# Vector-engine schedule of the HGRN gate preparation inside the input-projection loop (decay differences, key complement, weight-rest splitting)

A Trainium2 kernel in raw Bass, reviewed for correctness before it was run.

## The reference

~~~python
import math
import jax
import jax.numpy as jnp
from jax import lax
import numpy as np
D_MODEL = 1024
BATCH = 1
SEQ = 256
DEPTH = 2
N_A_LAYERS = DEPTH // 2
N_B_LAYERS = DEPTH - N_A_LAYERS
N_DENSE_LAYERS = (DEPTH + 1) // 2
N_MOE_LAYERS = DEPTH // 2
HGRN_EXPAND = 128
HGRN_HEADS = D_MODEL // HGRN_EXPAND
HGRN_DK = HGRN_EXPAND
HGRN_DV = D_MODEL // HGRN_HEADS
HGRN_CHUNK = 64
SWA_HEAD_DIM = 64
SWA_Q_HEADS = D_MODEL // SWA_HEAD_DIM
SWA_KV_HEADS = 4
SWA_GROUP = SWA_Q_HEADS // SWA_KV_HEADS
WINDOW = 128
REL_BUCKETS = 32
REL_MAX_DIST = 128
D_FF_DENSE = 2816
N_EXPERTS = 8
TOP_K = 2
D_FF_EXPERT = 3584
MOE_BLOCK = 256
NORM_EPS = 1e-6
kernel_name = 'hybrid_hgrn2_swa_yoco_moe'
def rmsnorm(x, gain):
    xf = x.astype(jnp.float32)
    y = xf * lax.rsqrt(jnp.mean(xf * xf, axis=-1, keepdims=True) + NORM_EPS)
    return (y * gain.astype(jnp.float32)).astype(x.dtype)
def hgrn2_mixer(hn, w_in, lb, g_norm, w_out):
    B, S, _ = hn.shape
    nc = S // HGRN_CHUNK
    proj = hn @ w_in
    q, f_raw, i_in, o_gate = jnp.split(proj, 4, axis=-1)
    lbf = lb.astype(jnp.float32)
    f = lbf + (1.0 - lbf) * jax.nn.sigmoid(f_raw.astype(jnp.float32))
    log_f = jnp.log(f)
    k = 1.0 - f
    def to_chunks(t, d):
        return t.astype(jnp.float32).reshape(B, nc, HGRN_CHUNK, HGRN_HEADS, d).transpose(1, 0, 3, 2, 4)
    qc = to_chunks(q, HGRN_DK)
    kc = to_chunks(k, HGRN_DK)
    vc = to_chunks(i_in, HGRN_DV)
    gc = to_chunks(log_f, HGRN_DK)
    causal = jnp.tril(jnp.ones((HGRN_CHUNK, HGRN_CHUNK), dtype=bool))
    def chunk_step(state, inp):
        qt, kt, vt, gt = inp
        b = jnp.cumsum(gt, axis=2)
        rel = b[:, :, :, None, :] - b[:, :, None, :, :]
        decay = jnp.exp(jnp.where(causal[:, :, None], rel, -jnp.inf))
        scores = jnp.einsum('bhtd,bhsd,bhtsd->bhts', qt, kt, decay)
        o = scores @ vt + jnp.einsum('bhtd,bhde->bhte', qt * jnp.exp(b), state)
        b_last = b[:, :, -1:, :]
        new_state = jnp.exp(b_last[:, :, 0, :])[..., None] * state + jnp.einsum(
            'bhsd,bhse->bhde', kt * jnp.exp(b_last - b), vt)
        return new_state, o
    s0 = jnp.zeros((B, HGRN_HEADS, HGRN_DK, HGRN_DV), jnp.float32)
    _, o = lax.scan(chunk_step, s0, (qc, kc, vc, gc))
    o = o.transpose(1, 0, 3, 2, 4).reshape(B, S, HGRN_HEADS, HGRN_DV)
    o = rmsnorm(o, g_norm).reshape(B, S, HGRN_HEADS * HGRN_DV)
    o = o * jax.nn.silu(o_gate.astype(jnp.float32))
    return o.astype(hn.dtype) @ w_out
def shared_kv(h, kv_norm, kv_w, k_gain):
    B, S, _ = h.shape
    nb = S // WINDOW
    hn = rmsnorm(h, kv_norm)
    kv = hn @ kv_w
    k, v = jnp.split(kv, 2, axis=-1)
    k = rmsnorm(k.reshape(B, S, SWA_KV_HEADS, SWA_HEAD_DIM), k_gain)
    v = v.reshape(B, S, SWA_KV_HEADS, SWA_HEAD_DIM)
    def band(t):
        tp = jnp.pad(t.astype(jnp.float32), ((0, 0), (WINDOW, 0), (0, 0), (0, 0)))
        tb = tp.reshape(B, nb + 1, WINDOW, SWA_KV_HEADS, SWA_HEAD_DIM)
        return jnp.concatenate([tb[:, :-1], tb[:, 1:]], axis=2)
    return band(k), band(v)
def rel_bucket(n):
    max_exact = REL_BUCKETS // 2
    nf = jnp.maximum(n, 1).astype(jnp.float32)
    large = max_exact + (jnp.log(nf / max_exact) / math.log(REL_MAX_DIST / max_exact)
                         * (REL_BUCKETS - max_exact)).astype(jnp.int32)
    large = jnp.minimum(large, REL_BUCKETS - 1)
    return jnp.where(n < max_exact, n, large)
def swa_attention(hn, k_band, v_band, w_q, q_gain, sink, rel_bias, w_o):
    B, S, _ = hn.shape
    nb = S // WINDOW
    q = (hn @ w_q).reshape(B, S, SWA_Q_HEADS, SWA_HEAD_DIM)
    q = rmsnorm(q, q_gain)
    qb = q.astype(jnp.float32).reshape(B, nb, WINDOW, SWA_KV_HEADS, SWA_GROUP, SWA_HEAD_DIM)
    scores = jnp.einsum('bnqkgd,bnskd->bnkgqs', qb, k_band) * (SWA_HEAD_DIM ** -0.5)
    qi = jnp.arange(WINDOW)[:, None]
    kj = jnp.arange(2 * WINDOW)[None, :]
    dist = qi + WINDOW - kj
    in_win = (dist >= 0) & (dist < WINDOW)
    bias = rel_bias.astype(jnp.float32)[rel_bucket(jnp.maximum(dist, 0))]
    bias = bias.transpose(2, 0, 1).reshape(SWA_KV_HEADS, SWA_GROUP, WINDOW, 2 * WINDOW)
    first_ok = (jnp.arange(nb)[:, None] > 0) | (jnp.arange(2 * WINDOW)[None, :] >= WINDOW)
    valid = in_win[None, :, :] & first_ok[:, None, :]
    logits = jnp.where(valid[None, :, None, None], scores + bias, -jnp.inf)
    sink_l = sink.astype(jnp.float32).reshape(SWA_KV_HEADS, SWA_GROUP)[None, None, :, :, None, None]
    m = jnp.maximum(jnp.max(logits, axis=-1, keepdims=True), sink_l)
    p = jnp.exp(logits - m)
    probs = p / (jnp.sum(p, axis=-1, keepdims=True) + jnp.exp(sink_l - m))
    out = jnp.einsum('bnkgqs,bnskd->bnqkgd', probs, v_band).reshape(B, S, SWA_Q_HEADS * SWA_HEAD_DIM)
    return out.astype(hn.dtype) @ w_o
def swiglu(hn, w_gate, w_up, w_down):
    return (jax.nn.silu(hn @ w_gate) * (hn @ w_up)) @ w_down
def moe_swiglu(hn, w_router, w_gate, w_up, w_down):
    B, S, D = hn.shape
    T = B * S
    A = T * TOP_K
    xt = hn.reshape(T, D)
    logits = (xt @ w_router).astype(jnp.float32)
    top_logit, top_idx = lax.top_k(logits, TOP_K)
    gates = jax.nn.softmax(top_logit, axis=-1)
    flat_e = top_idx.reshape(A)
    flat_tok = jnp.repeat(jnp.arange(T, dtype=jnp.int32), TOP_K)
    flat_g = gates.reshape(A)
    order = jnp.argsort(flat_e, stable=True)
    s_e = flat_e[order]
    s_tok = flat_tok[order]
    s_g = flat_g[order]
    counts = jnp.bincount(flat_e, length=N_EXPERTS)
    padded = (counts + MOE_BLOCK - 1) // MOE_BLOCK * MOE_BLOCK
    pad_end = jnp.cumsum(padded)
    pad_start = pad_end - padded
    grp_start = jnp.cumsum(counts) - counts
    dest = pad_start[s_e] + jnp.arange(A) - grp_start[s_e]
    m_pad = A + N_EXPERTS * MOE_BLOCK
    n_blk = m_pad // MOE_BLOCK
    row_tok = jnp.zeros((m_pad,), jnp.int32).at[dest].set(s_tok)
    row_g = jnp.zeros((m_pad,), jnp.float32).at[dest].set(s_g)
    blk_e = jnp.minimum(jnp.searchsorted(pad_end, jnp.arange(n_blk) * MOE_BLOCK, side='right'),
                        N_EXPERTS - 1)
    xs = xt[row_tok].reshape(n_blk, MOE_BLOCK, D)
    def expert_block(args):
        xb, e = args
        hid = jax.nn.silu(xb @ w_gate[e]) * (xb @ w_up[e])
        return hid @ w_down[e]
    yb = lax.map(expert_block, (xs, blk_e)).reshape(m_pad, D)
    y = jnp.zeros((T, D), hn.dtype).at[row_tok].add(
        (yb.astype(jnp.float32) * row_g[:, None]).astype(hn.dtype))
    return y.reshape(B, S, D)
def setup_inputs(seed: int = 0) -> dict:
    key = jax.random.key(seed)
    ks = jax.random.split(key, 24)
    D = D_MODEL
    f32 = jnp.float32
    def w(k, shape, fan_in):
        return jax.random.normal(k, shape, f32) * (fan_in ** -0.5)
    def gain(k, shape):
        return 1.0 + 0.05 * jax.random.normal(k, shape, f32)
    q_width = SWA_Q_HEADS * SWA_HEAD_DIM
    kv_width = 2 * SWA_KV_HEADS * SWA_HEAD_DIM
    return {
        'x': jax.random.normal(ks[0], (BATCH, SEQ, D), f32),
        'hgrn_w_in': w(ks[1], (N_A_LAYERS, D, 4 * D), D),
        'hgrn_lb': 0.1 * jax.random.normal(ks[2], (DEPTH + 1, D), f32),
        'hgrn_gnorm': gain(ks[3], (N_A_LAYERS, HGRN_DV)),
        'hgrn_w_out': w(ks[4], (N_A_LAYERS, D, D), D),
        'swa_w_q': w(ks[5], (N_B_LAYERS, D, q_width), D),
        'swa_q_gain': gain(ks[6], (N_B_LAYERS, SWA_HEAD_DIM)),
        'swa_sink': jax.random.normal(ks[7], (N_B_LAYERS, SWA_Q_HEADS), f32),
        'swa_w_o': w(ks[8], (N_B_LAYERS, q_width, D), q_width),
        'kv_norm': gain(ks[9], (D,)),
        'kv_w': w(ks[10], (D, kv_width), D),
        'k_gain': gain(ks[11], (SWA_HEAD_DIM,)),
        'rel_bias': 0.5 * jax.random.normal(ks[12], (REL_BUCKETS, SWA_Q_HEADS), f32),
        'attn_norm': gain(ks[13], (DEPTH, D)),
        'ffn_norm': gain(ks[14], (DEPTH, D)),
        'ffn_w_gate': w(ks[15], (N_DENSE_LAYERS, D, D_FF_DENSE), D),
        'ffn_w_up': w(ks[16], (N_DENSE_LAYERS, D, D_FF_DENSE), D),
        'ffn_w_down': w(ks[17], (N_DENSE_LAYERS, D_FF_DENSE, D), D_FF_DENSE),
        'moe_router': w(ks[18], (N_MOE_LAYERS, D, N_EXPERTS), D),
        'moe_w_gate': w(ks[19], (N_MOE_LAYERS, N_EXPERTS, D, D_FF_EXPERT), D),
        'moe_w_up': w(ks[20], (N_MOE_LAYERS, N_EXPERTS, D, D_FF_EXPERT), D),
        'moe_w_down': w(ks[21], (N_MOE_LAYERS, N_EXPERTS, D_FF_EXPERT, D), D_FF_EXPERT),
    }
def reference(x, hgrn_w_in, hgrn_lb, hgrn_gnorm, hgrn_w_out, swa_w_q, swa_q_gain, swa_sink,
              swa_w_o, kv_norm, kv_w, k_gain, rel_bias, attn_norm, ffn_norm, ffn_w_gate,
              ffn_w_up, ffn_w_down, moe_router, moe_w_gate, moe_w_up, moe_w_down):
    h = x
    lb_all = jnp.cumsum(jax.nn.softmax(hgrn_lb.astype(jnp.float32), axis=0), axis=0)
    k_band = None
    v_band = None
    for l in range(DEPTH):
        hn = rmsnorm(h, attn_norm[l])
        if l < N_A_LAYERS:
            a = l
            h = h + hgrn2_mixer(hn, hgrn_w_in[a], lb_all[l], hgrn_gnorm[a], hgrn_w_out[a])
        else:
            bi = l - N_A_LAYERS
            h = h + swa_attention(hn, k_band, v_band, swa_w_q[bi], swa_q_gain[bi], swa_sink[bi],
                                  rel_bias, swa_w_o[bi])
        hn = rmsnorm(h, ffn_norm[l])
        if l % 2 == 0:
            h = h + swiglu(hn, ffn_w_gate[l // 2], ffn_w_up[l // 2], ffn_w_down[l // 2])
        else:
            h = h + moe_swiglu(hn, moe_router[l // 2], moe_w_gate[l // 2], moe_w_up[l // 2],
                               moe_w_down[l // 2])
        if l == N_A_LAYERS - 1:
            k_band, v_band = shared_kv(h, kv_norm, kv_w, k_gain)
    return h
_drawn_inputs = setup_inputs
def setup_inputs(seed=0):
    import zlib
    import numpy as np
    out = dict(_drawn_inputs(seed))
    spreads = {}
    factors = {}
    for name, (base, spread) in spreads.items():
        noise = np.random.default_rng([zlib.crc32(name.encode()), seed]).standard_normal(out[name].shape)
        drawn = base * np.exp(spread * noise) if base else spread * noise
        out[name] = jnp.asarray(drawn.astype(out[name].dtype))
    for name, factor in factors.items():
        out[name] = (out[name] * factor).astype(out[name].dtype)
    return out
~~~

## The kernel before

This version passed the check below.

Parts that the change does not touch are left out, as marked.

~~~python
import math
from contextlib import ExitStack
import numpy as np
import concourse.bass as bass
from concourse import mybir
P = 128
D = 1024
KT = D // P
T = 256
TT = T // P
HEADS, HD = 8, 128
CH = 64
NCH = T // CH
QH, KVH, AD = 16, 4, 64
GRP = QH // KVH
WIN = 128
BUCKETS, MAX_DIST = 32, 128
FF = 2816
E, FE = 8, 3584
FKT = FE // P
LOOP_SLOT = 128
EPS = 1e-6
MASKED = -1e30
CW = 2048
RAW, SPLIT = 6, 3
LEAD = 2
N_IN, N_OUT, N_FF, N_DOWN, N_K, N_Q, N_V, N_O = 16, 4, 2 * FF // 256, FF // 256, 1, 4, 1, 4
C_OUT = N_IN
C_FF = C_OUT + N_OUT
C_DOWN = C_FF + N_FF
C_KV = C_DOWN + N_DOWN
C_Q = C_KV + N_K
C_V = C_Q + N_Q
C_O = C_V + N_V
C_MOE = C_O + N_O
CAP, GRPS, GTOK = 96, 3, 32
SUPERS = ((0, 512), (2048, 384))
N_UP, N_DN = 4 * KT, FE // 256
UP_RING, DN_RING = RAW + 2, 7
MAX_ITEMS = 13
ROWS = 1408
ZERO_ROW = ROWS - 1
K_ID, K_ANTI, K_TRI, K_STRICT, K_IOTA, K_HOT, K_MASK, K_END = 0, 128, 256, 640, 768, 896, 1280, 1664
K_ZERO, K_ALL = K_END, K_END + D
# ... lines 45 to 67 left out
def build_program(nc, a, out):
    f32, f32r = mybir.dt.float32, mybir.dt.float32r
    i32, u32 = mybir.dt.int32, mybir.dt.uint32
    ALU, ACT, AX = mybir.AluOpType, mybir.ActivationFunctionType, mybir.AxisListType
    MUL, ADD, SUB = ALU.mult, ALU.add, ALU.subtract
# ... lines 73 to 98 left out
    scratch = nc.dram_tensor("bias_rows", [QH, 3 * P], f32, kind="Internal").ap()
    slot_rows = nc.dram_tensor("slot_rows", [ROWS, D], f32, kind="Internal").ap()
    x_rows = slot_rows.rearrange("r (q d) -> (r q) d", q=4)
    ctx = ExitStack()
    with ctx:
        def sb(stack, name, shape, dt=f32):
            return stack.enter_context(nc.sbuf_tensor(name, shape, dt))
        def sem(name):
            return ctx.enter_context(nc.semaphore(name))
# ... lines 108 to 226 left out
        banks = [ctx.enter_context(nc.psum_tensor(f"bank{i}", [P, 512], f32)) for i in range(8)]
# ... lines 228 to 345 left out
        LOGIT_BANKS = ([banks[2], banks[3], banks[0]], [banks[4], banks[5], banks[1]])
        OUT_BANKS = [[banks[2], banks[3]], [banks[0], banks[4]]]
        TURN_ATT = 3 + HEADS + 4 + TT + 4 + 4 * KVH
        GROUPS = ((0, 0), (0, 1), (1, 0), (1, 1))
        FRESH_1 = [banks[4], banks[5], banks[2], banks[3]]
        FRESH_2 = {(0, 0): banks[6], (0, 1): banks[7], (1, 0): banks[4], (1, 1): banks[5]}
        LO_FFN, LO_KV, LO_Q = 4, 8, 12
        END_BANKS = [banks[1], banks[2], banks[5], banks[0]]
        TURN0 = TURN_ATT
        H_MOE = 8
        RAW_TURN = {(0, 0): banks[1], (0, 1): banks[5], (1, 0): banks[6], (1, 1): banks[7]}
        LOGITS = [banks[2][:, 0:E], banks[1][:, 0:E]]
        RANKS = [banks[0][:, 0:E], banks[6][:, 0:E]]
        COUNTS = banks[2][:, 2 * E:3 * E]
# ... lines 360 to 504 left out
        def _(act):
# ... lines 506 to 573 left out
            nxt[0] = 1
            round_to(LEAD - 1)
            act.wait_ge(x_loaded[1], 16)
            norm_stats(0, [1])
# ... lines 578 to 581 left out
            for c in range(N_IN):
                round_to(c + LEAD)
                if c >= 8:
                    act.wait_ge(chunk_used, c + 1)
# ... lines 586 to 632 left out
            for b in range(FF // 256):
                g = C_FF + 2 * b
                round_to(g + LEAD)
                act.wait_ge(gate_scaled, b + 1)
                nc.scalar.activation(ff_silu[:, b % 2, :], ff_silu[:, b % 2, :], ACT.Silu).then_inc(silu_ready, 1)
                round_to(g + 1 + LEAD)
                act.wait_ge(hid_ready, b + 1)
                nc.scalar.activation(mid_hi[:, 2 * b:2 * b + 2, :], ff_hid[:, b % 2, :].rearrange("p (k t) -> p k t", k=2),
# ... lines 641 to 681 left out
                use = ta[0] + 4 * g + 3
                act.wait_ge(turned, use + 1)
                nc.scalar.activation(ht_hi[:, 2 * g:2 * g + 2, :],
                                     turn[use % 2][:, :].rearrange("p (k t) -> p k t", k=2), ACT.Copy).then_inc(turn_hi, 1)
            for g in range(KVH):
                if g >= 2:
                    att_round(g - 2)
                act.wait_ge(negm_ready, g + 1)
                pr = prs[g % 2]
                l = LOGIT_BANKS[g % 2]
                for hh in range(GRP):
                    nc.scalar.activation(pr[:, hh, :], l[0][:, P * hh:P * hh + P], ACT.Exp, bias=negm[:, g, 0, hh:hh + 1],
                                         accum_out=rsum[:, g, 0, hh:hh + 1])
                for hh in range(GRP):
                    ins = nc.scalar.activation(pr[:, 4 + 2 * hh:6 + 2 * hh, :].rearrange("p k c -> p (k c)"),
                                               l[1 + hh % 2][:, 256 * (hh // 2):256 * (hh // 2) + 256], ACT.Exp,
                                               bias=negm[:, g, 1, hh:hh + 1], accum_out=rsum[:, g, 1, hh:hh + 1])
                nc.scalar.activation(sinkd[:, g, :, :], sinkd[:, g, :, :], ACT.Exp).then_inc(exps_ready, 1)
                if g == 0:
                    act.wait_ge(chunk_used, C_V + 1)
                    for t in range(TT):
                        nc.scalar.activation(vt[:, t, :], banks[1][:, 256 * t:256 * t + 256], ACT.Copy,
                                             scale=tok_rstd[:, 2, t:t + 1]).then_inc(kv_out, 1)
            att_round(KVH - 2)
            round_to(C_O + 3)
            att_round(KVH - 1)
            ta[0] += 4 * KVH
            assert ta[0] == TURN_ATT
            round_to(C_MOE - 1)
            def rows_copy(group):
                t, half = group
                act.wait_ge(raw_turned, 2 * t + half + 1)
                nc.scalar.activation(hnT[:, 4 * half:4 * half + 4, P * t:P * t + P],
                                     RAW_TURN[group][:, :].rearrange("p (k t) -> p k t", k=4), ACT.Copy).then_inc(rows_turned_act, 1)
            norm_stats(3, [0])
            rows_copy((0, 0))
            rows_copy((0, 1))
            rows_copy((1, 0))
            norm_stats(3, [1])
            act.wait_ge(gained, 2)
            act.wait_ge(rstd_ready, 3 + TT)
            nc.scalar.activation(xs[:, 1, :], xs[:, 1, :], ACT.Copy, scale=tok_rstd[:, 3, 1:2]).then_inc(hn_ready[1], 1)
            act.wait_ge(gap_ready, 1)
            nc.scalar.activation(gate[:, :, 1:2], gate[:, :, 1:2], ACT.Exp).then_inc(gap_exp, 1)
            nc.scalar.activation(warm[:, :], eps[:, :], ACT.Silu)
            assert ta[0] == TURN0 and nxt[0] == C_MOE
            act.wait_ge(routed, 1)
            n_items = act.value_load(items[0:1, 16:17], min_val=E, max_val=MAX_ITEMS)
            with act.Fori(0, n_items) as n:
                for sup, (_, w) in enumerate(SUPERS):
                    act.wait_ge(up_used, n * N_UP + (2 * sup + 1) * KT)
                    if sup:
                        act.wait_ge(e_hid_ready, n * (2 * GRPS) + GRPS)
                    for j in range(GRPS):
                        nc.scalar.activation(e_silu[:, j, 0:w], banks[j][:, 0:w], ACT.Silu).then_inc(e_silu_ready, 1)
                act.wait_ge(dn_used, n * N_DN + N_DN)
                nc.scalar.activation(yb[:, 0:512], banks[6][0:CAP, :], ACT.Copy)
                nc.scalar.activation(yb[0:GTOK, 768:1024], banks[6][CAP:P, 0:256], ACT.Copy)
                nc.scalar.activation(yb[GTOK:2 * GTOK, 768:1024], banks[6][CAP:P, 256:512], ACT.Copy).then_inc(yb_ready, 1)
                act.wait_ge(yb_ready, n * 2 + 3)
                act.sem_inc(act_pace, 1)
                act.dma_start(slot_rows[bass.ds(n * CAP, CAP), :], yb[:, :]).then_inc(y_stored, 16)
                act.wait_ge(y_stored, n * 16 + 16)
                act.sem_inc(act_pace, 1)
        @block.vector
        def _(dve):
            own = [0]
            nxt = [0]
            td = [0]
            def then(ins):
                own[0] += 1
                ins.then_inc(dve_own, 1)
                dve.wait_ge(dve_own, own[0])
            def rest_chunk(c, slot_raw, slot):
                dve.wait_ge(hi_ready, c + 1)
                nc.vector.tensor_tensor(w_lo[:, slot, :], raw[:, slot_raw, :], plain(w_hi[:, slot, :]), SUB).then_inc(split_ready, 1)
            def rest_to(c_last):
                while nxt[0] <= c_last:
                    c = nxt[0]
                    rest_chunk(c, c % RAW, c % SPLIT)
                    nxt[0] += 1
            def fresh_rest(hi, lo, gain_at, lo_at, group):
                t, half = group
                dve.wait_ge(fresh_hi, lo_at + 2 * t + half + 1)
                for k in range(4):
                    kt = 4 * half + k
                    ins = nc.vector.scalar_tensor_tensor(
                        out=lo[:, kt, P * t:P * t + P], in0=FRESH_2[group][:, P * k:P * k + P],
                        scalar=cols[:, gain_at + kt:gain_at + kt + 1], in1=plain(hi[:, kt, P * t:P * t + P]), op0=MUL, op1=SUB)
                ins.then_inc(fresh_lo, 1)
            def copy_row(i):
                dve.wait_ge(row_full, i + 1)
                nc.vector.tensor_copy(rstd_row[:, :], banks[5][:, 0:T]).then_inc(row_ready, 1)
            def turn_rest(hi, lo):
                for u in range(4):
                    dve.wait_ge(turn_hi, rounded[0] + 1)
                    bank = turn[td[0] % 2]
                    nc.vector.tensor_tensor(lo[:, 2 * u:2 * u + 2, :], bank[:, :].rearrange("p (k t) -> p k t", k=2),
                                            plain(hi[:, 2 * u:2 * u + 2, :]), SUB).then_inc(turn_free, 1)
                    td[0] += 1
                    rounded[0] += 1
            def turn_copy(dst, part=None):
                dve.wait_ge(turned, td[0] + 1)
                src = turn[td[0] % 2][:, :] if part is None else turn[td[0] % 2][:, 0:part]
                if len(dst.shape) == 3:
                    src = src.rearrange("p (a b) -> p a b", a=dst.shape[1])
                nc.vector.tensor_copy(dst, src).then_inc(turn_free, 1)
                td[0] += 1
            def add_part(c, done, group, bank, scale):
                t, half = group
                if group == (1, 1):
                    dve.wait_ge(chunk_used, c + 1)
                else:
                    dve.wait_ge(part_done, done + 2 * t + half + 1)
                part = h[:, t, 512 * half:512 * half + 512]
                if scale is None:
                    nc.vector.tensor_tensor(part, part, bank[:, :], ADD).then_inc(h_part, 1)
                else:
                    nc.vector.scalar_tensor_tensor(out=part, in0=bank[:, :], scalar=scale, in1=part, op0=MUL, op1=ADD).then_inc(h_part, 1)
            rounded = [0]
            nc.vector.memset(eT[:, 0, 0:P], 0.0).then_inc(blank_ready, 1)
            nc.vector.memset(eps[:, :], EPS).then_inc(eps_ready, 1)
            turn_copy(cols[:, 0:16], 16)
            dve.wait_ge(turn_free, 1)
            def rest_x(pairs):
                for u in pairs:
                    dve.wait_ge(fresh_hi, u + 1)
                    for k in range(2):
                        kt = 2 * u + k
                        ins = nc.vector.scalar_tensor_tensor(
                            out=ht_lo[:, kt, :], in0=FRESH_1[u][:, T * k:T * k + T], scalar=cols[:, kt:kt + 1],
                            in1=plain(ht_hi[:, kt, :]), op0=MUL, op1=SUB)
                    ins.then_inc(fresh_lo, 1)
            half_chunk = lambda buf, part: buf[:, 0, 1024 * part:1024 * part + 1024]
            rest_x((0, 1))
            dve.wait_ge(first_hi, 1)
            nc.vector.tensor_tensor(half_chunk(w_lo, 0), half_chunk(raw, 0), plain(half_chunk(w_hi, 0)), SUB).then_inc(first_lo, 1)
            rest_x((2, 3))
            dve.wait_ge(hi_ready, 1)
            nc.vector.tensor_tensor(half_chunk(w_lo, 1), half_chunk(raw, 1), plain(half_chunk(w_hi, 1)), SUB).then_inc(split_ready, 1)
            nxt[0] = 1
            rest_to(LEAD - 1)
            turn_copy(cols[:, 16:64], 48)
            dve.wait_ge(turn_free, 2)
            l = [cols[:, 40 + 8 * i:48 + 8 * i] for i in range(3)]
            then(nc.vector.tensor_tensor(lb[:, 3, :], l[0], l[1], ALU.max))
            then(nc.vector.tensor_tensor(lb[:, 3, :], lb[:, 3, :], l[2], ALU.max))
            nc.vector.tensor_tensor(lb[:, 0:3, :], cols[:, 40:64].rearrange("p (l k) -> p l k", l=3),
                                    lb[:, 3:4, :].to_broadcast([P, 3, 8]), SUB).then_inc(lb_logit, 1)
            dve.wait_ge(lb_exp, 1)
            then(nc.vector.tensor_tensor(lb[:, 4, :], lb[:, 0, :], lb[:, 1, :], ADD))
            then(nc.vector.tensor_tensor(lb[:, 4, :], lb[:, 4, :], lb[:, 2, :], ADD))
            then(nc.vector.reciprocal(lb[:, 5, :], lb[:, 4, :]))
            then(nc.vector.tensor_tensor(lb[:, 6, :], lb[:, 0, :], lb[:, 5, :], MUL))
            then(nc.vector.tensor_scalar(lb[:, 7, :], lb[:, 6, :], -1.0, 1.0, MUL, ADD))
            def chunks(buf):
                return buf[:, :, :].rearrange("p h (c s) -> p h c s", s=CH)
            def mask_scores(hd):
                dve.wait_ge(turned, td[0] + 1)
                if hd >= 2:
                    dve.wait_ge(o_done, hd - 1)
                nc.vector.tensor_tensor(sc[:, hd % 2, :], turn[td[0] % 2][:, 0:3 * P], const[:, K_TRI:K_TRI + 3 * P],
                                        MUL).then_inc(turn_free, 1)
                td[0] += 1
            flatT = lambda buf: buf[:, :, :].rearrange("p h t -> p (h t)")
            def scale_features(c):
                dst = fT if c < 4 else qT
                i = c % 4
                dve.wait_ge(chunk_used, c + 1)
                nc.vector.tensor_tensor(dst[:, 2 * i:2 * i + 2, :], proj_bank(c)[:, :].rearrange("p (k t) -> p k t", k=2),
                                        rstd_row[:, :].unsqueeze(1).to_broadcast([P, 2, T]), MUL).then_inc(feat_free, 1)
            for c in range(N_IN):
                rest_to(c + LEAD)
                if c == 0:
                    copy_row(0)
                    dve.wait_ge(row_ready, 1)
                if c < 8:
                    scale_features(c)
                if c == 2:
                    dve.wait_ge(turned, td[0] + 1)
                    nc.vector.tensor_tensor(bias_row[:, :], turn[td[0] % 2][0:QH, 0:3 * P], const[0:QH, K_MASK:K_MASK + 3 * P],
                                            ADD).then_inc(bias_made, 1)
                    dve.wait_ge(bias_made, 1)
                    then(nc.vector.tensor_scalar(qgain[:, :], qgain[:, :], AD ** -0.5, None, MUL))
                    nc.vector.tensor_tensor(kgain[:, :], kgain[:, :], qgain[:, :], MUL).then_inc(turn_free, 1)
                    td[0] += 1
                if c < 4:
                    dve.wait_ge(f_sigmoid, c + 1)
                    for hd in (2 * c, 2 * c + 1):
                        nc.vector.tensor_scalar(fT[:, hd, :], fT[:, hd, :], lb[:, 7, hd:hd + 1], lb[:, 6, hd:hd + 1],
                                                MUL, ADD).then_inc(f_ready, 1)
                if c == 5:
                    dve.wait_ge(ln_ready, 1)
                    dve.wait_ge(keep_ready, 1)
                    for part in (slice(0, 1024), slice(1024, 2048)):
                        if part.start:
                            rest_to(c + LEAD + 1)
                        scanned = nc.vector.tensor_tensor_scan(flatT(eT)[:, part], xs[:, :, :].rearrange("p t d -> p (t d)")[:, part],
                                                               flatT(gT)[:, part], 0.0, MUL, ADD)
                    then(scanned)
                if c == 6:
                    rest_to(c + LEAD + 1)
                    then(nc.vector.tensor_copy(mid[:, :, :], chunks(eT)[:, :, :, CH // 2 - 1]))
                    then(nc.vector.tensor_copy(tot[:, :, :], chunks(eT)[:, :, :, CH - 1]))
                    nc.vector.tensor_tensor(chunks(gT), chunks(eT), mid[:, :, :].unsqueeze(3).to_broadcast([P, HEADS, NCH, CH]),
                                            SUB).then_inc(rel_ready, 1)
                    dve.wait_ge(rel_ready, 1)
                    for i in range(1, NCH):
                        if i > 1:
                            then(nc.vector.tensor_tensor(tot[:, :, i - 1], tot[:, :, i - 1], tot[:, :, i - 2], ADD))
                        then(nc.vector.tensor_tensor(mid[:, :, i], mid[:, :, i], tot[:, :, i - 1], ADD))
                    k = 0
                    for j in range(NCH - 1):
                        for i in range(j + 1, NCH):
                            ins = nc.vector.tensor_tensor(dec[:, k, :], mid[:, :, i], mid[:, :, j], SUB)
                            k += 1
                    ins.then_inc(decays, 1)
                if c == 7:
                    nc.vector.tensor_scalar(flatT(fT), flatT(fT), -1.0, 1.0, MUL, ADD)
                if c == 9:
                    dve.wait_ge(exp_ready, 1)
                    dve.wait_ge(feat_free, 8)
                    nc.vector.tensor_tensor(flatT(qT), flatT(qT), flatT(eT), MUL).then_inc(q_scaled, 1)
                if c == 11:
                    dve.wait_ge(expk_ready, 1)
                    nc.vector.tensor_tensor(flatT(fT), flatT(fT), flatT(eT), MUL)
                    dve.wait_ge(dec_ready, 1)
                    dve.wait_ge(q_scaled, 1)
                if c in (11, 12, 13):
                    j = c - 11
                    k = sum(NCH - 1 - jj for jj in range(j))
                    for i in range(j + 1, NCH):
                        ins = nc.vector.tensor_tensor(q_from[j][:, :, i - j - 1, :], chunks(qT)[:, :, i, :],
                                                      dec[:, k + i - j - 1, :].unsqueeze(2).to_broadcast([P, HEADS, CH]), MUL)
                    if c == 13:
                        ins.then_inc(hgrn_ready, 1)
                if c >= 14:
                    mask_scores(2 * (c - 14))
                    mask_scores(2 * (c - 14) + 1)
            def head_sums(n):
                b = 2 * (n % 2) + n // 2
                dve.wait_ge(sq_ready, n + 1)
                nc.vector.tensor_reduce(ssq[:, 4 * n:4 * n + 4],
                                        eT[:, 2 * b:2 * b + 2, :].rearrange("p h t -> p (h t)").rearrange("p (n e) -> p n e", e=HD),
                                        AX.X, ADD).then_inc(ssq_ready, 1)
            for hd in range(4, HEADS):
                mask_scores(hd)
                if hd in (5, 6):
                    head_sums(hd - 5)
            y = flatT(qT)
            for i in range(2):
                dve.wait_ge(root_ready, i + 1)
                part = rstd[:, 4 * TT * i:4 * TT * i + 4 * TT]
                then(nc.vector.reciprocal(part, part))
                if i == 0:
                    dve.wait_ge(og_ready, TT)
                    dve.wait_ge(o_done, HEADS)
                for hd in range(4 * i, 4 * i + 4):
                    for t in range(TT):
                        at = 4 * TT * i + 4 * t + hd % 4
                        ins = nc.vector.scalar_tensor_tensor(
                            out=y[:, D * t + HD * hd:D * t + HD * hd + HD], in0=banks[2 * t + i][:, HD * (hd % 4):HD * (hd % 4) + HD],
                            scalar=rstd[:, at:at + 1], in1=og[:, t, HD * hd:HD * hd + HD], op0=MUL, op1=MUL)
                    if hd % 2:
                        ins.then_inc(y_ready, 1)
                    if hd == 1:
                        head_sums(2)
                        head_sums(3)
            turn_rest(ht_hi, ht_lo)
            rest_to(C_FF)
            add = lambda t, half: add_part(C_FF - 1, 0, (t, half), banks[2 * t + half], None)
            rest = lambda t, half: fresh_rest(ht_hi, ht_lo, 16, LO_FFN, (t, half))
            add(0, 0)
            add(0, 1)
            add(1, 0)
            rest(0, 0)
            add(1, 1)
            rest(0, 1)
            rest(1, 0)
            rest(1, 1)
            rest_to(C_FF + 1)
            for b in range(FF // 256):
                g = C_FF + 2 * b
                rest_to(g + LEAD)
                if b == 4:
                    dve.wait_ge(router_loaded, 16)
                    nc.vector.tensor_tensor(router[:, :, :], router[:, :, :], cols[:, 24:32].unsqueeze(2).to_broadcast([P, KT, E]),
                                            MUL).then_inc(router_scaled, 1)
                if b == 0:
                    copy_row(1)
                    dve.wait_ge(row_ready, 2)
                else:
                    dve.wait_ge(hid_ready, b)
                dve.wait_ge(chunk_used, g + 1)
                nc.vector.tensor_tensor(ff_silu[:, b % 2, :].rearrange("p (k t) -> p k t", k=2),
                                        banks[2 * (b % 2)][:, :].rearrange("p (k t) -> p k t", k=2),
                                        rstd_row[:, :].unsqueeze(1).to_broadcast([P, 2, T]), MUL).then_inc(gate_scaled, 1)
                rest_to(g + 1 + LEAD)
                if b >= 1:
                    dve.wait_ge(mid_rounded, b)
                    nc.vector.tensor_tensor(mid_lo[:, 2 * b - 2:2 * b, :], ff_hid[:, (b - 1) % 2, :].rearrange("p (k t) -> p k t", k=2),
                                            plain(mid_hi[:, 2 * b - 2:2 * b, :]), SUB).then_inc(mid_split, 1)
                dve.wait_ge(silu_ready, b + 1)
                dve.wait_ge(chunk_used, g + 2)
                nc.vector.tensor_tensor(ff_hid[:, b % 2, :], ff_silu[:, b % 2, :], banks[2 * (b % 2) + 1][:, :],
                                        MUL).then_inc(hid_ready, 1)
            b = FF // 256
            dve.wait_ge(mid_rounded, b)
            nc.vector.tensor_tensor(mid_lo[:, 2 * b - 2:2 * b, :], ff_hid[:, (b - 1) % 2, :].rearrange("p (k t) -> p k t", k=2),
                                    plain(mid_hi[:, 2 * b - 2:2 * b, :]), SUB).then_inc(mid_split, 1)
            rest_to(C_KV)
            down_to = [[banks[4], banks[5]], [banks[2], banks[3]]]
            add = lambda t, half: add_part(C_KV - 1, 3, (t, half), down_to[t][half], tok_rstd[:, 1, t:t + 1])
            rest = lambda t, half: fresh_rest(kv_hi, kv_lo, 32, LO_KV, (t, half))
            add(0, 0)
            add(0, 1)
            add(1, 0)
            rest(0, 0)
            add(1, 1)
            rest(0, 1)
            rest(1, 0)
            rest(1, 1)
            rest_to(C_Q)
            for group in GROUPS:
                fresh_rest(ht_hi, ht_lo, 8, LO_Q, group)
            rest_to(C_Q + 1)
            dve.wait_ge(kv_out, 2 * TT)
            heads = lambda ap: ap.rearrange("p (n e) -> p n e", e=AD)
            kflat = kk[:, :, :].rearrange("p t c -> p (t c)")
            nc.vector.tensor_reduce(ssq[:, 0:TT * KVH], heads(ksq[:, :, :].rearrange("p t c -> p (t c)")), AX.X, ADD).then_inc(ssq_ready, 1)
            dve.wait_ge(root_ready, 3)
            then(nc.vector.reciprocal(rstd[:, 0:TT * KVH], rstd[:, 0:TT * KVH]))
            then(nc.vector.tensor_tensor(heads(kflat), heads(kflat), rstd[:, 0:TT * KVH].unsqueeze(2).to_broadcast([P, TT * KVH, AD]), MUL))
            for i in range(2):
                nc.vector.tensor_tensor(k2[:, :, :, i, :].rearrange("p t g e -> p (t g) e"), heads(kflat),
                                        kgain[:, :].unsqueeze(1).to_broadcast([P, TT * KVH, AD]), MUL).then_inc(keys_ready, 1)
            rest_to(C_Q + 3)
            def query_sums(half):
                for t in range(TT):
                    dve.wait_ge(sq_ready, 4 + TT * half + t + 1)
                    at = QH * half + 8 * t
                    nc.vector.tensor_reduce(ssq[:, at:at + 8], heads(xs[:, t, 512 * half:512 * half + 512]), AX.X, ADD).then_inc(ssq_ready, 1)
            def query_norms(half):
                dve.wait_ge(root_ready, 4 + half)
                both = rstd[:, QH * half:QH * half + QH]
                then(nc.vector.reciprocal(both, both))
                for t in range(TT):
                    at = QH * half + 8 * t
                    part = rstd[:, at:at + 8]
                    then(nc.vector.tensor_scalar(part, part, tok_rstd[:, 2, t:t + 1], None, MUL))
                    nc.vector.tensor_tensor(heads(xs[:, t, 512 * half:512 * half + 512]), heads(banks[2 + 2 * half + t][:, :]),
                                            part.unsqueeze(2).to_broadcast([P, 8, AD]), MUL).then_inc(q_normed, 1)
            query_sums(0)
            query_norms(0)
            for t in range(TT):
                turn_copy(kT[:, :, P * t:P * t + P])
            for t in range(TT):
                turn_copy(aqT[:, 0:4, P * t:P * t + P])
            rest_to(C_O)
            query_sums(1)
            query_norms(1)
            def largest(g):
                l = LOGIT_BANKS[g % 2]
                for i in (1, 0):
                    dve.wait_ge(logits_full, 3 * g + 2 - i)
                    then(nc.vector.reduce_max(mx[:, g, 1, i:GRP:2], l[1 + i][:, :].rearrange("p (h k) -> p h k", h=2), axis=AX.X))
                dve.wait_ge(logits_full, 3 * g + 3)
                then(nc.vector.reduce_max(mx[:, g, 0, :], l[0][:, :].rearrange("p (h k) -> p h k", h=4), axis=AX.X))
                snk = sink[:, GRP * g:GRP * g + GRP].unsqueeze(1).to_broadcast([P, TT, GRP])
                then(nc.vector.tensor_tensor(mx[:, g, :, :], mx[:, g, :, :], snk, ALU.max))
                nc.vector.tensor_tensor(sinkd[:, g, :, :], snk, mx[:, g, :, :], SUB)
                nc.vector.tensor_scalar(negm[:, g, :, :], mx[:, g, :, :], -1.0, None, MUL).then_inc(negm_ready, 1)
            def normalise(g):
                pr = prs[g % 2]
                dve.wait_ge(exps_ready, g + 1)
                then(nc.vector.tensor_tensor(rsum[:, g, :, :], rsum[:, g, :, :], sinkd[:, g, :, :], ADD))
                then(nc.vector.reciprocal(rsum[:, g, :, :], rsum[:, g, :, :]))
                nc.vector.tensor_tensor(pr[:, 0:4, :], pr[:, 0:4, :], rsum[:, g, 0, :].unsqueeze(2).to_broadcast([P, 4, P]),
                                        MUL).then_inc(probs_ready, 1)
                p1 = pr[:, 4:12, :].rearrange("p (h k) c -> p h (k c)", k=2)
                nc.vector.tensor_tensor(p1, p1, rsum[:, g, 1, :].unsqueeze(2).to_broadcast([P, 4, 2 * P]), MUL).then_inc(probs_ready, 1)
            def att_rest(g):
                dve.wait_ge(turn_hi, rounded[0] + 1)
                nc.vector.tensor_tensor(ht_lo[:, 2 * g:2 * g + 2, :], turn[td[0] % 2][:, :].rearrange("p (k t) -> p k t", k=2),
                                        plain(ht_hi[:, 2 * g:2 * g + 2, :]), SUB).then_inc(turn_free, 1)
                rounded[0] += 1
                td[0] += 1
            largest(0)
            for t in range(TT):
                turn_copy(aqT[:, 4:8, P * t:P * t + P])
            rest_to(C_O + 1)
            normalise(0)
            largest(1)
            for g in range(KVH):
                if g == KVH - 1:
                    rest_to(C_O + 2)
                for u in range(3):
                    turn_copy(pTs[g % 2][:, 4 * u:4 * u + 4, :])
                if g + 1 < KVH:
                    normalise(g + 1)
                if g + 2 < KVH:
                    largest(g + 2)
                if g == KVH - 1:
                    rest_to(C_O + 3)
                att_rest(g)
            rest_to(C_MOE - 1)
            add = lambda t, half: add_part(C_MOE - 1, 6, (t, half), OUT_BANKS[t][half], None)
            add(0, 0)
            add(0, 1)
            iota8 = const[:, K_IOTA:K_IOTA + E]
            nc.vector.memset(ones[:, :], 1.0)
            nc.vector.memset(over[:, :], 0.0)
            nc.vector.tensor_scalar(base[:, :], iota8, float(CAP), None, MUL)
            nc.vector.tensor_scalar(steps[:, :], const[:, K_IOTA:K_IOTA + 44], float(GTOK), float(GTOK), MUL, ADD)
            nc.vector.tensor_scalar(quarters[:, :], const[:, K_IOTA:K_IOTA + 4], float(GTOK), None, MUL)
            then(nc.vector.tensor_scalar(late[:, :], iota8, -1.0, float(E - 1), MUL, ADD))
            add(1, 0)
            dve.wait_ge(rstd_ready, 4)
# ... lines 1100 to 1614 left out
_INS = ["x", "hgrn_w_in", "hgrn_lb", "hgrn_gnorm", "hgrn_w_out", "swa_w_q", "swa_q_gain", "swa_sink", "swa_w_o",
        "kv_norm", "kv_w", "k_gain", "rel_bias", "attn_norm", "ffn_norm", "ffn_w_gate", "ffn_w_up", "ffn_w_down",
        "moe_router", "moe_w_gate", "moe_w_up", "moe_w_down"]
def kernel(**inputs):
# ... lines 1619 to 1623 left out
    aps = {name: nc.dram_tensor(f"in_{name}", v.shape, mybir.dt.from_np(v.dtype), kind="ExternalInput").ap()
           for name, v in arrays.items()}
    out = nc.dram_tensor("out", (1, T, D), mybir.dt.float32, kind="ExternalOutput").ap()
# ... lines 1627 to 1630 left out
~~~

## The change

The change spreads the Vector engine's HGRN preparation more evenly over the sixteen input-projection chunks. Chunk 6 keeps the midpoint and total copies and the relative log-decay. The prefix sums and pairwise decays move to chunk 7, behind one extra weight-rest split, so that the tensor engine gets its low-order weights sooner. The key complement `1 - f` moves from chunk 7 to chunk 10, just before its first use at chunk 11, to make room.

~~~diff
--- before.py
+++ after.py
@@ -878,14 +878,16 @@
                             rest_to(c + LEAD + 1)
                         scanned = nc.vector.tensor_tensor_scan(flatT(eT)[:, part], xs[:, :, :].rearrange("p t d -> p (t d)")[:, part],
                                                                flatT(gT)[:, part], 0.0, MUL, ADD)
                     then(scanned)
+                if c in (6, 7):
+                    rest_to(c + LEAD + 1)
                 if c == 6:
-                    rest_to(c + LEAD + 1)
                     then(nc.vector.tensor_copy(mid[:, :, :], chunks(eT)[:, :, :, CH // 2 - 1]))
                     then(nc.vector.tensor_copy(tot[:, :, :], chunks(eT)[:, :, :, CH - 1]))
                     nc.vector.tensor_tensor(chunks(gT), chunks(eT), mid[:, :, :].unsqueeze(3).to_broadcast([P, HEADS, NCH, CH]),
                                             SUB).then_inc(rel_ready, 1)
+                if c == 7:
                     dve.wait_ge(rel_ready, 1)
                     for i in range(1, NCH):
                         if i > 1:
                             then(nc.vector.tensor_tensor(tot[:, :, i - 1], tot[:, :, i - 1], tot[:, :, i - 2], ADD))
@@ -895,9 +897,9 @@
                         for i in range(j + 1, NCH):
                             ins = nc.vector.tensor_tensor(dec[:, k, :], mid[:, :, i], mid[:, :, j], SUB)
                             k += 1
                     ins.then_inc(decays, 1)
-                if c == 7:
+                if c == 10:
                     nc.vector.tensor_scalar(flatT(fT), flatT(fT), -1.0, 1.0, MUL, ADD)
                 if c == 9:
                     dve.wait_ge(exp_ready, 1)
                     dve.wait_ge(feat_free, 8)
~~~

## The check

The check is the build for the chip, then a run in the instruction-level simulator with its race detector on. The run must end, and the outputs must be finite and agree with the reference within bounds. The ways it can end:

A. it passes
B. a data race: two accesses to the same memory (SBUF, PSUM or DRAM) that nothing orders, a PSUM bank conflict among them
C. a semaphore race: a wait that different increments can meet, or an increment or clear that is not ordered with a wait and can change what the wait sees
D. deadlock or hang: instructions wait on each other for ever, whether the build finds the cycle, the simulator stops, or the run times out
E. NaN or inf turns up in an output or on the way
F. wrong values: finite, but they differ from the reference by more than the check allows
G. a read of memory that was never written or still holds another tile's data, or an access out of bounds
H. the build refuses the kernel: no space, an operand or instruction that the hardware rules do not allow, or a check of the builder such as low-precision accumulation
I. the chip stops the program with an error

## The review, before the run

Order of risk: the `fT` chain, the new `rest_to` against the Scalar engine's hidden waits, then the split prefix block.

**`fT`: complement at c = 10, product at c = 11.** The moved line is `nc.vector.tensor_scalar(flatT(fT), flatT(fT), -1.0, 1.0, MUL, ADD)`. It has no `then` and no increment. The next reader and writer of the same bytes is `nc.vector.tensor_tensor(flatT(fT), flatT(fT), flatT(eT), MUL)` at c = 11, on the same engine.

The Trainium skill's page "VectorE: DVE Perf Modes" says the pipeline drain does not make a same-engine read-after-write safe without a semaphore. It measured that one intervening Vector op also removes the stale read on silicon. The code, however, waits on a semaphore for its same-engine dependencies, through `then`, `dve.wait_ge(rel_ready, 1)` and `dve.wait_ge(q_scaled, 1)`. A happens-before detector would want that too.

In the old order the complement ran at c = 7. The c = 9 product then raised `q_scaled`. The Scalar engine must wait on that before it overwrites `eT` with the key exponential, and it then raises `expk_ready`, on which c = 11 waits. That chain covered the earlier `fT` write because it precedes `q_scaled` in the same queue.

In the new order the complement comes after the `q_scaled` increment, so that chain no longer covers it. The Vector stream after it is:
- c = 11 `rest_to(13)`: it waits for `hi_ready` 14, then issues the split that raises `split_ready` to 14.
- `dve.wait_ge(expk_ready, 1)`, then the `fT` product.

The first increment after the complement is `split_ready` 14, and it is issued after the `hi_ready` 14 wait. So `hi_ready` 14 cannot depend on the complement. `expk_ready` could cover it only if the Scalar engine first saw a consequence of `split_ready` 14, such as `chunk_used` 14. With `act.wait_ge(chunk_used, c + 1)` that is Scalar trip 13, late for a value the Vector engine needs at trip 11. The waits on `dec_ready` and `q_scaled` come after the product. Nothing visible orders the pair. On the visible code this is a read-after-write and write-after-write race over all of `fT`. The values would probably still be right, because a `w_lo` split runs between them.

**Extra `rest_to(10)` at c = 7.** It waits for `hi_ready` 11, which the Scalar engine gives in `round_to(10)` at its trip 8. Slot 10 % 3 = 1 last held chunk 7, and `scale_features(7)` has already waited for `chunk_used` 8. A cycle needs the Scalar engine to wait on `decays` before it rounds chunk 10. That wait is not shown. If it sits in trip 7, the kernel hangs; in trip 8 or later it is safe. `dec_ready` is first needed at c = 11, which favours later. At c = 6 `rest_to(9)` is unchanged. Afterwards c = 8 adds nothing, and c = 9, 10, 11 split chunks 11, 12, 13, so each chunk is split exactly once.

**Prefix and decay split.** `mid` and `tot` are written with `then`. The read of `mid` for `gT` raises `rel_ready`, and c = 7 waits on it before rewriting `mid`. The sums are each closed by `then`, and `decays` is still raised once by the last `dec` write. Safe.

**`fT` against other engines.** The Scalar logarithm reads `fT` before `ln_ready`, which c = 5 waits on. The tensor engine reads the keys after `hgrn_ready` at c = 13. Moving the complement does not cross either.

**`qT`, `eT`, `gT`.** The c = 9 product still waits for `exp_ready` and `feat_free` 8; the writes at c = 6 are unchanged.

**Shapes, numerics, space.** No operand, buffer or formula changes. `1 - f` is still applied once before the multiplication.

The place that deserves least trust is the c = 10 complement with its c = 11 consumer.

A 18%, B 65%, C 2%, D 11%, E 0.5%, F 2%, G 0.5%, H 0.5%, I 0.5%.

Forecast: B.

## The result

The version failed with a data race.

~~~text
RaceCondition: Single-core race (core 0)
READ(fT) without proper synchronization with prior op WRITE(fT) which is DVE instruction #72, but this READ is only synchronized with DVE instructions through #70.
Prior Instruction I-1544 : DVE TensorScalarPtr out=[dt.float32@fT_set:[[2048, 128], [1, 2048]]] in=[dt.float32@fT_set:[[2048, 128], [1, 2048]], -1, 1] op0=AluOpType.mult reverse0=False op1=AluOpType.add reverse1=False apply_transpose=False is_tensor_scalar_addr=False is_scalar_tensor_tensor=False is_tensor_tensor_scan=False negate_second_output=False 
Current Instruction I-1548 : DVE TensorTensor wait:S[expk_ready]>=1 out=[dt.float32@fT_set:[[2048, 128], [1, 2048]]] in=[dt.float32@fT_set:[[2048, 128], [1, 2048]], dt.float32@eT_set:[[2048, 128], [1, 2048]]] op=AluOpType.mult 
~~~

## The repair

A later version passed the same check. Against the failing version:

~~~diff
--- before.py
+++ after.py
@@ -893,19 +893,19 @@
                             then(nc.vector.tensor_tensor(tot[:, :, i - 1], tot[:, :, i - 1], tot[:, :, i - 2], ADD))
                         then(nc.vector.tensor_tensor(mid[:, :, i], mid[:, :, i], tot[:, :, i - 1], ADD))
                     k = 0
                     for j in range(NCH - 1):
                         for i in range(j + 1, NCH):
                             ins = nc.vector.tensor_tensor(dec[:, k, :], mid[:, :, i], mid[:, :, j], SUB)
                             k += 1
                     ins.then_inc(decays, 1)
                 if c == 10:
-                    nc.vector.tensor_scalar(flatT(fT), flatT(fT), -1.0, 1.0, MUL, ADD)
+                    then(nc.vector.tensor_scalar(flatT(fT), flatT(fT), -1.0, 1.0, MUL, ADD))
                 if c == 9:
                     dve.wait_ge(exp_ready, 1)
                     dve.wait_ge(feat_free, 8)
                     nc.vector.tensor_tensor(flatT(qT), flatT(qT), flatT(eT), MUL).then_inc(q_scaled, 1)
                 if c == 11:
                     dve.wait_ge(expk_ready, 1)
                     nc.vector.tensor_tensor(flatT(fT), flatT(fT), flatT(eT), MUL)
                     dve.wait_ge(dec_ready, 1)
                     dve.wait_ge(q_scaled, 1)
~~~

## Why

**The fault.** The change moved this line from chunk 7 to chunk 10 and left it bare:

`nc.vector.tensor_scalar(flatT(fT), flatT(fT), -1.0, 1.0, MUL, ADD)`

It raises no semaphore. At chunk 11 the same engine reads and rewrites the same bytes:

`nc.vector.tensor_tensor(flatT(fT), flatT(fT), flatT(eT), MUL)`

The only wait placed directly before that product is `dve.wait_ge(expk_ready, 1)`.

**The numbers in the message.** Count the Vector engine's data instructions from 1, leaving out waits:

- The lines before the loop give 23.
- Chunks 0 to 5 end at 28, 32, 39, 43, 45 and 50.
- Chunk 6 gives 51 to 55: `scale_features`, the split of chunk 9, the two copies, and the subtraction into `gT`.
- Chunk 7 gives 56 to 68: `scale_features`, the split of chunk 10, five prefix sums and six `dec` differences.
- Chunk 8 gives none, because chunk 10 is already split.
- Chunk 9 gives 69, the split of chunk 11, and 70, the `qT` product that raises `q_scaled`.
- Chunk 10 gives 71, the split of chunk 12, and 72, the complement.
- Chunk 11 gives 73, the split of chunk 13, and 74, the `fT` product.

So #72 is the complement, and #70 is the instruction that carries `.then_inc(q_scaled, 1)`. The message says that the read is synchronized only through #70. That fits a chain from `q_scaled` through the Scalar engine to `expk_ready`. Such a chain vouches for the Vector engine's work up to #70 and for nothing later.

**Why the earlier version passed.** The complement ran in chunk 7, before the `qT` product of chunk 9. The `q_scaled` chain therefore covered it without any wait of its own. The move carried it past the increment on which its ordering depended. The other two waits in the `if c == 11:` block, on `dec_ready` and `q_scaled`, stand after the product. A wait on `q_scaled` placed earlier would still reach only #70.

**The repair.** It changes one line, wrapping the complement in `then(...)`. The helper adds `ins.then_inc(dve_own, 1)` and then `dve.wait_ge(dve_own, own[0])`. The Vector engine issues nothing further until the complement has completed, so the product is ordered after it. This is a real order and cures the race; it does not merely hide it from the checker.

The rest of the change stayed in the version that passed: the extra `rest_to(c + LEAD + 1)` at chunk 7 and the prefix sums and decays moved there. They have nothing to do with the failure.

**Not settled.** The Scalar lines between `q_scaled` and `expk_ready` are among those left out, so that link is inferred from #70. The run stopped at the race, so it does not show whether the values would have been right. Moving the complement back before the `qT` product should also order it; not run in this schedule.

## On a chip

Harm on a chip is possible but not shown: the Trainium skill's page "VectorE: DVE Perf Modes" says that the pipeline drain does not make a same-engine read after a write safe, and it measured stale reads between consecutive operations. The same page found that one intervening Vector operation removed the stale read, and by the code the split of chunk 13 lies between the two here, so the values might well come out right. No chip run is shown.

## The review in hindsight

The review was right about the place and the letter. The deciding step was: "In the new order the complement comes after the `q_scaled` increment, so that chain no longer covers it." It then went through each later increment and wait up to the product, and noted that the waits on `dec_ready` and `q_scaled` come after it.

The message agrees with that reading: the last covered instruction, #70, counts out to the `qT` product that raises `q_scaled`. The review's caution that the values would probably still be right was kept separate from the question of order, which is what the detector judges.

The next suspicion, a hang from the extra `rest_to` at chunk 7, rested on Scalar lines that are left out. The repaired version keeps that call and passes, so it was not a fault.

## What to carry to other kernels

When an instruction moves later in one engine's stream, find the increment that used to vouch for it and check whether the move carries it past that increment. For a write with no increment of its own, look for a later increment on the same engine, attached to an engine instruction, that its consumer's wait actually depends on. Program order on the Vector engine did not satisfy the race detector here, and the Trainium skill says that it does not make a same-engine read after a write safe on silicon either. Close such a pair with a completion increment on the write and a wait for it before the read.
